# A change to a kernel

A Trainium2 kernel in raw Bass. Each change is traced through the code before it is run; then its result is given, and at the end why.

## The inputs

From the reference program:

~~~python
D_MODEL = 1024
BATCH = 1
SEQ = 256
DEPTH = 2
DEC_BATCH = 1
DEC_SEQ = 32
PAST_LEN = 256
CHUNK = 64
Q_BLOCK = 128
N_A_LAYERS = DEPTH // 2
N_B_LAYERS = DEPTH - N_A_LAYERS
MLA_HEADS = 12
QK_NOPE_DIM = 64
QK_ROPE_DIM = 32
V_HEAD_DIM = 64
Q_LORA = 384
KV_LORA = 256
ROPE_BASE = 10000.0
DIFF_HEADS = 6
DIFF_DIM = 64
MEM_LEN = 256
MEM_HEADS = 4
MEM_DIM = 64
MEM_WIDTH = MEM_HEADS * MEM_DIM
MAIN_WIDTH = MLA_HEADS * V_HEAD_DIM
MIX_WIDTH = MAIN_WIDTH + MEM_WIDTH
A_IN = Q_LORA + KV_LORA + QK_ROPE_DIM + MEM_WIDTH
B_Q = DIFF_HEADS * 2 * DIFF_DIM
B_IN = B_Q + MEM_WIDTH
B_V = DIFF_HEADS * 2 * DIFF_DIM
NUM_BUCKETS = 32
MAX_DISTANCE = 128
N_EXPERTS = 16
N_GROUPS = 4
EXPERTS_PER_GROUP = N_EXPERTS // N_GROUPS
TOP_K = 2
D_EXPERT = 512
DN_ALPHA = (2 * DEPTH) ** 0.25
DN_BETA = (8 * DEPTH) ** -0.25
EPS = 1e-6
kernel_name = 'yoco_mla_diffattn_grouped_moe_stream_step'
~~~

The reference program's inputs, by name, type and shape:

~~~text
x_prompt: float32 [1, 256, 1024]
x_sample: float32 [1, 32, 1024]
cache_mla_ckv: float32 [1, 1, 256, 256]
cache_mla_kpe: float32 [1, 1, 256, 32]
cache_diff_k: float32 [1, 256, 6, 2, 64]
cache_diff_v: float32 [1, 256, 6, 128]
cache_mem_k: float32 [2, 1, 256, 4, 64]
cache_mem_v: float32 [2, 1, 256, 4, 64]
mem_prompt: float32 [1, 256, 1024]
w_in_a: float32 [1, 1024, 928]
q_norm_g: float32 [1, 384]
kv_norm_g: float32 [1, 256]
w_uq: float32 [1, 384, 1152]
w_ukv: float32 [1, 256, 1536]
w_in_b: float32 [1, 1024, 1024]
w_kv_shared: float32 [1024, 1536]
lambda_q1: float32 [1, 64]
lambda_k1: float32 [1, 64]
lambda_q2: float32 [1, 64]
lambda_k2: float32 [1, 64]
diff_norm_g: float32 [1, 128]
rel_bias: float32 [32, 6]
w_mem_kv: float32 [2, 1024, 512]
w_out: float32 [2, 1024, 1024]
ln1_g: float32 [2, 1024]
ln1_b: float32 [2, 1024]
ln2_g: float32 [2, 1024]
ln2_b: float32 [2, 1024]
router_w: float32 [1024, 16]
router_bias: float32 [16]
expert_w_gate: float32 [2, 16, 1024, 512]
expert_w_up: float32 [2, 16, 1024, 512]
expert_w_down: float32 [2, 16, 512, 1024]
~~~

## The kernel

This version passes the check below. Parts that the changes do not touch are left out, as marked.

~~~python
import math
from contextlib import ExitStack
import numpy as np
import concourse.bass as bass
from concourse import mybir
F32 = mybir.dt.float32
I32 = mybir.dt.int32
BF16 = mybir.dt.bfloat16
U32 = mybir.dt.uint32
ALU = mybir.AluOpType
ACT = mybir.ActivationFunctionType
AX = mybir.AxisListType
D = 1024
SEQ, DEC, PAST, MEM = 256, 32, 256, 256
NT = SEQ + DEC
NK = SEQ + PAST + DEC
DEPTH = 2
CHUNK = 64
P = 128
KC = D // P
# ... lines 21 to 24 left out
BQ = BH * 2 * BD
# ... lines 26 to 29 left out
NE, NG, EPG, FE = 16, 4, 4, 512
# ... lines 31 to 35 left out
ALPHA = (2 * DEPTH) ** 0.25
# ... lines 37 to 39 left out
TOKS = [(0, P), (P, P), (2 * P, DEC)]
# ... lines 41 to 86 left out
def encoder_step(nc, ins, outs):
    ctx = ExitStack()
    with ctx:
        def sem(name):
            return ctx.enter_context(nc.semaphore(name))
        ARENA = 52900
        arena = ctx.enter_context(nc.sbuf_tensor("arena", [P, ARENA], F32))
# ... lines 94 to 96 left out
            def cut(self, *dims):
                n = int(np.prod(dims))
                v = arena[:, self.at:self.at + n]
                self.at += n
                assert self.at <= self.end, (self.at, self.end)
                if len(dims) == 2:
                    v = v.rearrange("p (a b) -> p a b", a=dims[0])
                elif len(dims) == 3:
                    v = v.rearrange("p (a b c) -> p a b c", a=dims[0], b=dims[1])
                return v
        SLOT = 4096
        base = Region(0)
        ring = [base.cut(SLOT) for _ in range(6)]
        x_tok = base.cut(3, D)
        x_feat = base.cut(KC, NT)
        const = base.cut(CONST_W)
        router_w = base.cut(KC, NE)
        router_b = base.cut(NE)
        g_q = base.cut(QL // P)
        g_kv = base.cut(KVL)
        g_diff = base.cut(2 * BD)
        eps_col = base.cut(1)
        lam_rows = base.cut(4, BD)
        lam_s = base.cut(8)
        map_coef = base.cut(1)
# ... lines 122 to 127 stand in the diff
        gates = base.cut(2, 3)
        flag = ctx.enter_context(nc.sbuf_tensor("flag", [1, 1], I32))
        starts = ctx.enter_context(nc.sbuf_tensor("starts", [1, PASSES * NE], I32))
        out_row = ctx.enter_context(nc.sbuf_tensor("out_row", [P, 2 * 3], U32))
# ... lines 132 to 134 left out
        ident, ones, tri = cst("ident"), cst("ones"), cst("tri")
        Z = base.at
# ... lines 137 to 139 left out
        ln_par = Region(Z + 3 * D).cut(2, D)
# ... lines 141 to 194 left out
        r_exp = zr.cut(48)
# ... lines 196 to 210 left out
        counts = zr.cut(64)
# ... lines 212 to 227 left out
        presets = sem("presets"); r_cleared = sem("r_cleared")
        w_in = {n: sem("w_" + n) for n in ("mem0", "mem1", "ina", "uq", "ukv", "out0", "kvs", "inb", "out1")}
        gu_in = [sem(f"gu_in{j}") for j in range(2)]
        dn_in = [sem(f"dn_in{j}") for j in range(2)]
        proj_ready = sem("proj_ready")
        evac = {"a": sem("evac_act"), "v": sem("evac_dve")}
        act_own = sem("act_own"); dve_own = sem("dve_own"); pool_own = sem("pool_own")
        kv_done = sem("kv_done")
        kpe_ready = sem("kpe_ready"); kpe_spread = sem("kpe_spread")
        cq_ready = sem("cq_ready"); kv_root = sem("kv_root")
        q_ready = sem("q_ready")
        scores_ready = sem("scores_ready"); stats_ready = sem("stats_ready"); exp_done = sem("exp_done")
        probs_ready = sem("probs_ready"); pt_ready = sem("pt_ready"); pt_copied = sem("pt_copied")
# ... lines 241 to 247 stand in the diff
        packed = [sem(f"packed{j}") for j in range(2)]
        xg_ready = [sem(f"xg_ready{j}") for j in range(2)]
        gu_ready = [sem(f"gu_ready{j}") for j in range(2)]
        sig_ready = [sem(f"sig_ready{j}") for j in range(2)]
# ... lines 252 to 254 left out
        y_ready = [sem(f"y_ready{j}") for j in range(2)]
# ... lines 256 to 258 left out
        back_in = [sem(f"back_in{t}") for t in range(3)]
        OV = ("ov_w", "ov_pk", "ov_xg", "ov_gu", "ov_sig", "ov_h", "ov_ht", "ov_htc", "ov_y", "ov_yc", "ov_st", "ov_dve")
        ov = [{n: sem(f"{n}_{l}") for n in OV} for l in range(DEPTH)]
        out_mem = sem("out_mem"); out_kv = sem("out_kv"); out_dk = sem("out_dk"); out_y = sem("out_y")
        RING0, RING = 5, 3
        stages = [
            ("bias", "v"), ("memx", "av" * 2), ("memkv", "av" * 2), ("x0", "vavav"), ("memt0", "av"),
# ... lines 266 to 275 stand in the diff
            job0[name] = len(order)
            order += who
        def emptied(n):
            return evac[order[n]], order[:n + 1].count(order[n])
        def ring_bank(n):
            return bank[RING0 + n % RING]
        def mine(name, who):
            a = job0[name]
            s = dict(stages)[name]
            return [(k, a + k) for k in range(len(s)) if s[k] == who]
        def job_end(name):
            return job0[name] + len(dict(stages)[name])
# ... lines 288 to 297 left out
        T_LAG, O_LAG = 2, 3
        w_mem = [ring[l][:, :].rearrange("p (k f) -> p k f", k=KC) for l in range(2)]
        w_ina = [ring[2 + i][:, 0:4 * A_IN].rearrange("p (k f) -> p k f", k=4) for i in range(2)]
# ... lines 301 to 308 stand in the diff
        def wait_if(eng, s, value):
            if not isinstance(value, int) or value > 0:
                eng.wait_ge(s, value)
        class Own:
            def __init__(self, eng, own):
                self.eng, self.own, self.n, self.last = eng, own, {}, None
            def __call__(self, ins, s=None):
                s = self.own if s is None else s
                self.n[s.name] = self.n.get(s.name, 0) + 1
                ins.then_inc(s, 1)
                self.last = (s, self.n[s.name])
            def settle(self):
                self.eng.wait_ge(*self.last)
        @block.sync
        def _(sp):
            sp.dma_start(x_tok[:, 0:2, :], ins["x_prompt"][0].rearrange("(t p) d -> p t d", p=P)).then_inc(x_in, 16)
            sp.wait_ge(x_cleared, 1)
            sp.dma_start(x_tok[0:DEC, 2, :], ins["x_sample"][0]).then_inc(x_in, 16)
            for l in range(2):
                sp.dma_start(w_mem[l], ins["w_mem_kv"][l].rearrange("(p k) f -> p k f", k=KC)).then_inc(w_in[f"mem{l}"], 16)
            ina = ins["w_in_a"][0].rearrange("(p k) f -> p k f", k=KC)
            for i in range(2):
                sp.dma_start(w_ina[i], ina[:, 4 * i:4 * i + 4, :]).then_inc(w_in["ina"], 16)
            sp.dma_start(w_ukv, ins["w_ukv"][0].rearrange("(k p) f -> p k f", p=P)).then_inc(w_in["ukv"], 16)
            sp.dma_start(w_uq, ins["w_uq"][0].rearrange("(k p) f -> p k f", p=P)).then_inc(w_in["uq"], 16)
            for n in range(job0["memkv"] + 2, job0["memkv"] + 4):
                sp.wait_ge(*emptied(n))
# ... lines 336 to 340 left out
            for o, c, w in (("ckv", 0, KVL), ("kpe", KVL, ROPE)):
                sp.dma_start(outs[f"new_mla_{o}_prompt"][0, 0].rearrange("(t p) f -> p t f", p=P),
                             ckv_new[:, 0:2, c:c + w]).then_inc(out_kv, 16)
                sp.dma_start(outs[f"new_mla_{o}_sample"][0, 0], ckv_new[0:DEC, 2, c:c + w]).then_inc(out_kv, 16)
            def half_loads(name, src, after):
                sp.wait_ge(proj_ready, job_end(after))
                v = src.rearrange("(p k) f -> p k f", k=KC)
                for i in range(2):
                    sp.dma_start(w_out[i], v[:, 4 * i:4 * i + 4, :]).then_inc(w_in[name], 16)
            def load_up(l, e, j, s):
                for u, name in enumerate(("expert_w_gate", "expert_w_up")):
                    src = ins[name][l][bass.ds(e, 1)].rearrange("o (p k) f -> (o p) k f", k=KC)
                    sp.dma_start(gu[j][:, u], src).then_inc(s, 16)
            def load_down(l, e, j, s):
                src = ins["expert_w_down"][l].rearrange("e (h p c) n -> e p h c n", h=2, c=2)
                for h in range(2):
                    sp.dma_start(dn[j][:, h], src[bass.ds(e, 1), :, h].rearrange("o p c n -> (o p) c n")).then_inc(s, 16)
            def experts(l, before_up0, before_down, before_up1):
                sp.wait_ge(proj_ready, job_end(before_up0))
                load_up(l, 0, 0, gu_in[0])
                sp.wait_ge(proj_ready, job_end(before_down))
                load_down(l, 0, 0, dn_in[0])
                load_down(l, 1, 1, dn_in[1])
                sp.wait_ge(proj_ready, job_end(before_up1))
                load_up(l, 1, 1, gu_in[1])
                with sp.Fori(1, NE // 2) as i:
                    for j in range(2):
                        sp.wait_ge(gu_ready[j], i + 8 * l)
# ... lines 369 to 374 stand in the diff
                with sp.If(more > 0):
                    load_up(l, 0, 0, ov[l]["ov_w"])
                    load_down(l, 0, 0, ov[l]["ov_w"])
                    with sp.Fori(1, NE) as e:
                        sp.wait_ge(ov[l]["ov_y"], (PASSES - 1) * e)
# ... lines 380 to 395 stand in the diff
            sp.wait_ge(out_mem, 64)
            for dst, src in ((mem_raw1[:, 0], outs["new_mem_k_prompt"][1, 0]), (mem_v1, outs["new_mem_v_prompt"][1, 0]),
                             (mem_raw1[:, 1], ins["cache_mem_k"][1, 0]), (smem_v1, ins["cache_mem_v"][1, 0])):
                sp.dma_start(dst, src.rearrange("(t p) h d -> p t (h d)", p=P)).then_inc(mem1_in, 16)
# ... lines 400 to 403 left out
                v = flat[heads, a:a + P * (BIAS_W - 1)].rearrange("h (q w) -> q h w", w=BIAS_W - 1)
                return v[0:rows, :, 0:cols]
            sp.dma_start(bias_p[:, :, 0:P], skewed(0, slice(0, BH), P, P)).then_inc(bias_p_in, 16)
# ... lines 407 to 424 stand in the diff
        def _(pe):
            mm, tr = nc.tensor.matmul, nc.tensor.transpose
            job = [0]
            def fill(name=None):
                n = job[0]
                if name:
                    assert job0[name] == n, (name, n, job0[name])
                if n >= RING:
                    pe.wait_ge(*emptied(n - RING))
# ... lines 434 to 448 stand in the diff
                    kind, h = steps[l][n]
                    if n >= 3:
                        pe.wait_ge(exp_done, s0 + n - 2)
# ... lines 452 to 454 left out
                    if kind == "mp":
                        r = slice(64 * (h % 2), 64 * (h % 2) + 64)
                        for qt in range(2):
                            last = mm(b[:, 256 * qt:256 * qt + 256], q[r, h // 2, P * qt:P * qt + P],
# ... lines 459 to 540 left out
                for n in range(NS[l] + O_LAG):
# ... lines 542 to 544 left out
                    if l == 1 and n == 5:
                        for k in range(RING):
                            pe.wait_ge(*emptied(job[0] - 1 - k))
# ... lines 548 to 553 left out
            def keys_queries(g):
                if g == 0:
                    pe.wait_ge(cq_ready, 1)
                for hh in range(4):
                    h = 4 * g + hh
                    for n in range(2):
# ... lines 560 to 563 left out
                        last.then_inc(proj_ready, 1)
                for hh in range(4):
# ... lines 566 to 570 left out
                    last.then_inc(proj_ready, 1)
                    pe.wait_ge(*emptied(job[0] - 1))
                    b = fill()
                    mm(b[NOPE:QKD, 0:NT], cst("rot", slice(NOPE, QKD)), q_feat[NOPE:QKD, hh, :], start=True, stop=True,
                       tile_position=(64, 64)).then_inc(proj_ready, 1)
            def project_out(l):
                pe.wait_ge(w_in[f"out{l}"], 32)
                for t, (a, n) in enumerate(TOKS[:2]):
                    for c in range(2):
                        b = fill(f"out{l}" if (t, c) == (0, 0) else None)
                        if (t, c) == (0, 0):
                            pe.wait_ge(*emptied(job0[f"out{l}"] - 1))
                            pe.wait_ge(*emptied(job0[f"out{l}"] - 2))
                        for k in range(KC):
# ... lines 585 to 591 stand in the diff
                                  w_out[k // 4][:, k % 4, D // 4 * c:D // 4 * (c + 1)],
# ... lines 593 to 606 stand in the diff
                    for u in range(t):
                        mm(b[0:n, NE * t:NE * (t + 1)], ones[:, 0:n], sel_any[:, NE * u:NE * (u + 1)],
                           start=u == 0, stop=False)
                    mm(b[0:n, NE * t:NE * (t + 1)], tri[0:n, 0:n], sel_any[0:n, NE * t:NE * (t + 1)],
                       start=t == 0, stop=True)
                for t, (a, n) in enumerate(TOKS):
                    last = mm(b[:, 3 * NE:4 * NE], ones[0:n, :], sel_any[0:n, NE * t:NE * (t + 1)],
                              start=t == 0, stop=t == 2)
                last.then_inc(proj_ready, 1)
# ... lines 616 to 641 left out
            def experts(l):
# ... lines 643 to 645 left out
                def up(i, j):
                    pe.wait_ge(gu_in[j], 32 * i + 256 * l + 32)
                    pe.wait_ge(xg_ready[j], i + 8 * l + 1)
                    expert_up(j).then_inc(gu_ready[j], 1)
                def down(i, j):
# ... lines 651 to 656 left out
                    expert_down(j).then_inc(y_ready[j], 1)
# ... lines 658 to 694 left out
            mm(b[0:BH, 0:BIAS_W], rel_tab[0:32, :], onehot[0:32, :], start=True, stop=True).then_inc(proj_ready, 1)
            pe.wait_ge(mem_in_s, 16)
            for t in range(2):
                for k0 in (0, 4):
# ... lines 699 to 701 left out
                    last.then_inc(proj_ready, 1)
            for l in range(2):
                pe.wait_ge(w_in[f"mem{l}"], 16)
                for t in range(2):
                    b = fill("memkv" if (l, t) == (0, 0) else None)
                    if (l, t) == (0, 0):
                        pe.wait_ge(*emptied(job0["memkv"] - 1))
                        pe.wait_ge(*emptied(job0["memkv"] - 2))
# ... lines 710 to 712 left out
                    last.then_inc(proj_ready, 1)
            pe.wait_ge(x_in, 32)
            to_features("x0", x_tok, None, 0)
            pe.wait_ge(*emptied(job0["memkv"] + 1))
            pe.wait_ge(*emptied(job0["memkv"]))
            pe.wait_ge(smem_in, 32)
            for s, src in enumerate((mem_k0[:, 0], smem_k0)):
# ... lines 720 to 723 left out
                last.then_inc(proj_ready, 1)
            pe.wait_ge(w_in["ina"], 32)
            pe.wait_ge(*emptied(job0["x0"] + 4))
            pe.wait_ge(*emptied(job0["x0"] + 3))
            for t, (a, n) in enumerate(TOKS):
# ... lines 729 to 732 left out
                last.then_inc(proj_ready, 1)
            for name, c0, cn in (("cq", 0, 3), ("qm", QL + KVL + ROPE, 2)):
                for c in range(cn):
# ... lines 736 to 739 left out
                    last.then_inc(proj_ready, 1)
            b = fill("cqss")
            pe.wait_ge(*emptied(job0["cq"] + 2))
            for c in range(3):
                last = mm(b[:, 0:NT], ones, cq_sq[:, c, :], start=c == 0, stop=c == 2)
            last.then_inc(proj_ready, 1)
# ... lines 746 to 748 left out
            for c in range(2):
# ... lines 750 to 752 left out
                last.then_inc(proj_ready, 1)
# ... lines 754 to 756 left out
            last.then_inc(proj_ready, 1)
# ... lines 758 to 761 left out
            last.then_inc(proj_ready, 1)
            b = fill()
            mm(b[NOPE:QKD, 0:DEC], ckv_new[0:DEC, 2, KVL:KVL + ROPE], ident[0:DEC, 0:DEC], start=True, stop=True,
               tile_position=(0, 64)).then_inc(proj_ready, 1)
            pe.wait_ge(w_in["ukv"], 16)
            pe.wait_ge(*emptied(job0["ckvt"] + 2))
            pe.wait_ge(*emptied(job0["ckvt"] + 1))
            for i, (a, n) in enumerate(KEYS):
                for c in range(2):
                    b = fill("v0" if (i, c) == (0, 0) else None)
                    for k in range(2):
                        wv = w_ukv[:, k, :].rearrange("p (h f) -> p h f", f=P)[:, 6 * c:6 * c + 6, NOPE:P]
                        last = mm(b[0:n, 0:384].rearrange("p (h f) -> p h f", f=VD), ckv_feat[:, k, a:a + n], wv,
                                  start=k == 0, stop=k == 1)
                    last.then_inc(proj_ready, 1)
            pe.wait_ge(w_in["uq"], 16)
# ... lines 778 to 784 stand in the diff
            pe.wait_ge(w_in["kvs"], 48)
            for t, (a, n) in enumerate(TOKS[:2]):
                for c in range(3):
                    b = fill("kvs" if (t, c) == (0, 0) else None)
                    if (t, c) == (0, 0):
                        pe.wait_ge(*emptied(job0["kvs"] - 1))
                        pe.wait_ge(*emptied(job0["kvs"] - 2))
                    for k in range(KC):
                        last = mm(b[0:n, :], x_feat[:, k, a:a + n], w_kvs[c][:, k, :], start=k == 0, stop=k == KC - 1)
                    last.then_inc(proj_ready, 1)
            b = fill()
# ... lines 796 to 801 left out
            last.then_inc(proj_ready, 1)
            pe.wait_ge(w_in["inb"], 32)
            for c in range(8):
# ... lines 805 to 808 left out
                last.then_inc(proj_ready, 1)
            pe.wait_ge(diff_in, 32)
            for h in range(BH):
                b = fill("kt1" if h == 0 else None)
                if h == 0:
                    for n in (job0["kvs"] + 4, job0["kvs"] + 6):
                        pe.wait_ge(*emptied(n))
                for i, (src, t) in enumerate(((k_new, 0), (k_new, 1), (k_past, 0), (k_past, 1))):
                    last = tr(b[:, P * i:P * i + P], src[:, t, P * h:P * h + P], ident)
                last.then_inc(proj_ready, 1)
            b = fill()
            for h in range(BH):
                last = tr(b[:, DEC * h:DEC * h + DEC], k_new[0:DEC, 2, P * h:P * h + P], ident[0:DEC, 0:DEC])
            last.then_inc(proj_ready, 1)
            pe.wait_ge(mem1_in, 64)
            for s in range(2):
                b = fill("memt1" if s == 0 else None)
                for c in range(2):
                    for t in range(2):
                        last = tr(b[:, MEM * c + P * t:MEM * c + P * t + P], mem_raw1[:, s, t, P * c:P * c + P], ident)
                last.then_inc(proj_ready, 1)
            for n in range(job0["memt1"] - 2, job0["memt1"] + 2):
                pe.wait_ge(*emptied(n))
# ... lines 832 to 838 stand in the diff
        def _(ac):
            own = Own(ac, act_own)
            f = nc.scalar.activation
            def jobs(name):
                for k, n in mine(name, "a"):
                    ac.wait_ge(proj_ready, n + 1)
                    yield k, ring_bank(n)
            def out_of(ins):
                own(ins, evac["a"])
            ac.dma_start(const, ins["constants"]).then_inc(const_in, 16)
            ac.dma_start(rel_tab[0:32, :], ins["rel_bias"]).then_inc(bias_in, 16)
            ac.dma_start(onehot[0:32, :], ins["bucket_onehot"]).then_inc(bias_in, 16)
            ac.dma_start(mem_in, ins["mem_prompt"][0].rearrange("(t p) d -> p t d", p=P)).then_inc(mem_in_s, 16)
            ac.dma_start(smem_k0, ins["cache_mem_k"][0, 0].rearrange("(t p) h d -> p t (h d)", p=P)).then_inc(smem_in, 16)
            ac.dma_start(smem_v, ins["cache_mem_v"][0, 0].rearrange("(t p) h d -> p t (h d)", p=P)).then_inc(smem_in, 16)
            ac.dma_start(router_w, ins["router_w"].rearrange("(p k) e -> p k e", k=KC)).then_inc(small_in, 16)
            ac.dma_start(router_b, ins["router_bias"].partition_broadcast(P)).then_inc(small_in, 16)
            with nc.allow_non_contiguous_dma(reason="384 gains onto partitions"):
                ac.dma_start(g_q, ins["q_norm_g"][0].rearrange("(c p) -> p c", p=P)).then_inc(small_in, 16)
            ac.dma_start(g_kv, ins["kv_norm_g"][0].partition_broadcast(P)).then_inc(small_in, 16)
            ac.dma_start(g_diff, ins["diff_norm_g"][0].partition_broadcast(P)).then_inc(small_in, 16)
            for i, name in enumerate(("lambda_q1", "lambda_k1", "lambda_q2", "lambda_k2")):
                ac.dma_start(lam_rows[:, i, :], ins[name][0].partition_broadcast(P)).then_inc(lam_in, 16)
            def copies(name, dst):
                for k, b in jobs(name):
                    d, s = dst(k, b)
                    out_of(nc.scalar.copy(d, s))
            def feat_dst(k, b):
                if k == 4:
                    return (x_feat[:, :, SEQ:NT], b[:, 0:KC * DEC].rearrange("p (k n) -> p k n", n=DEC))
                t, k0 = k // 2, 4 * (k % 2)
                return x_feat[:, k0:k0 + 4, P * t:P * t + P], b[:, :].rearrange("p (k n) -> p k n", n=P)
# ... lines 871 to 896 left out
            def attention(l):
                s0 = sum(NS[:l])
                def exps(n):
# ... lines 900 to 911 left out
                    elif kind == "dp":
                        for m in range(2):
                            for i, (a, z) in enumerate(SEGS[kind]):
                                c = 2 * i + m
                                last = f(prob1[:, n % 2, m, a:z], prob1[:, n % 2, m, a:z], ACT.Exp,
                                         bias=neg_max[:, n % 3, c:c + 1], accum_out=row_sum[:, n % 3, c:c + 1])
                                if (m, i) != (1, 1):
                                    own(last)
                    else:
                        nk = MEM if kind == "ms" else NSK
                        src = p[:, 0:nk] if kind == "ds" else b[:, 0:nk]
# ... lines 923 to 942 left out
            def keys_queries(g):
                for k, b in jobs(f"kq{g}"):
                    hh = k // 2 % 4
                    if k < 8:
# ... lines 947 to 955 stand in the diff
                return nc.scalar.copy(xg[:, j].rearrange("p k n -> p (k n)"), bank[5 + j][:, :])
            def experts(l):
                def take(i, j):
                    ac.wait_ge(packed[j], i + 8 * l + 1)
                    fill_xg(j).then_inc(xg_ready[j], 1)
                def gate(i, j):
                    ac.wait_ge(gu_ready[j], i + 8 * l + 1)
                    act_expert(j).then_inc(sig_ready[j], 1)
                def store(i, j):
                    at = i + 8 * l
                    wait_if(ac, y_stored[j], 32 * i + 256 * l)
                    ac.wait_ge(y_ready[j], at + 1)
# ... lines 968 to 990 left out
                with ac.If(more > 0):
# ... lines 992 to 994 left out
                    with ac.Fori(0, NE) as e:
                        with ac.Fori(0, PASSES - 1) as q:
# ... lines 997 to 1004 left out
                            for c in range(2):
                                ac.dma_start(y_dram[bass.ds(CAP * e + ROWS * q + ROWS, CAP), 512 * c:512 * c + 512],
                                             y_out[64 * c:64 * c + 64, 0, :]).then_inc(o["ov_st"], 16)
# ... lines 1008 to 1015 stand in the diff
                    out_of(f(r_exp[0:DEC, 2 * NE:3 * NE], b[0:DEC, 2 * NE:3 * NE], ACT.Exp, scale=-1.0))
                for t in range(3):
                    own(nc.scalar.copy(x_part[:, 0, t, :], x_tok[:, t, :]), part_ready)
                for t in range(3):
# ... lines 1020 to 1026 stand in the diff
            def kvs_dst(k, b):
                t, c = k // 3, k % 3
                n = TOKS[t][1]
                kt = (0, 1, 4)[t]
# ... lines 1031 to 1033 left out
            for k, b in jobs("kvs"):
# ... lines 1035 to 1050 left out
        def _(ve):
            own = Own(ve, dve_own)
            V = nc.vector
            tt, ts, stt, red = V.tensor_tensor, V.tensor_scalar, V.scalar_tensor_tensor, V.tensor_reduce
            def step(ins, s=None):
                own(ins, s)
                own.settle()
            def jobs(name):
                for k, n in mine(name, "v"):
                    ve.wait_ge(proj_ready, n + 1)
                    yield k, ring_bank(n)
            def out_of(ins):
                own(ins, evac["v"])
            def copies(name, dst):
                for k, b in jobs(name):
                    d, s = dst(k, b)
                    out_of(V.tensor_copy(d, s))
            def feat_dst(k, b):
                if k == 4:
                    return (x_feat[:, :, SEQ:NT], b[:, 0:KC * DEC].rearrange("p (k n) -> p k n", n=DEC))
                t, k0 = k // 2, 4 * (k % 2)
                return x_feat[:, k0:k0 + 4, P * t:P * t + P], b[:, :].rearrange("p (k n) -> p k n", n=P)
# ... lines 1073 to 1079 left out
            ve.wait_ge(evac["a"], order[:job0["memkv"] + 3].count("a"))
# ... lines 1081 to 1084 left out
            ve.wait_ge(lam_in, 64)
# ... lines 1086 to 1090 left out
            ve.wait_ge(small_in, 80)
            ve.wait_ge(kv_root, 1)
# ... lines 1093 to 1104 left out
            ve.wait_ge(*emptied(job0["cqss"]))
# ... lines 1106 to 1138 left out
            def attention(l):
                s0 = sum(NS[:l])
                def stats(n):
                    kind, h = steps[l][n]
                    ve.wait_ge(scores_ready, s0 + n + 1)
# ... lines 1144 to 1151 left out
                    elif kind == "dp":
                        if s0 + n >= 2:
                            ve.wait_ge(pt_ready, s0 + n - 1)
# ... lines 1155 to 1159 left out
                    elif kind == "ds":
                        if s0 + n >= 2:
                            ve.wait_ge(pt_ready, s0 + n - 1)
# ... lines 1163 to 1168 left out
                def post(n):
                    kind, h = steps[l][n]
                    own.settle()
                    ve.wait_ge(exp_done, s0 + n + 1)
# ... lines 1173 to 1193 left out
                def outputs(n):
                    kind, h = steps[l][n]
                    ve.wait_ge(o_ready, s0 + n + 1)
# ... lines 1197 to 1204 left out
                    else:
                        c = MAIN if kind == "ms" else 256 * h
                        own(V.tensor_copy(mix[0:DEC, 2, c:c + 256], b[0:DEC, 0:256]), o_copied)
                if l == 0:
                    ve.wait_ge(out_mem, 64)
                for n in range(NS[l] + O_LAG):
                    if l == 0 and n < NS[0] and n >= 5 and (n - 5) % 5 == 0:
                        if n == 5:
                            ve.wait_ge(kpe_spread, 1)
                        keys_queries((n - 5) // 5)
                    if n < NS[l]:
                        stats(n)
                    if 1 <= n <= NS[l]:
# ... lines 1218 to 1237 stand in the diff
                step(ts(score, r_exp, 1.0, None, ALU.add))
                step(V.reciprocal(score, score))
                step(tt(biased.rearrange("p (t e) -> p t e", e=NE), score.rearrange("p (t e) -> p t e", e=NE),
                        router_b.unsqueeze(1).broadcast_to([P, 3, NE]), ALU.add))
                def ranks(src, n, g, e, out):
                    v = src.rearrange("p (g e) -> p g e", e=4)
                    other, self_ = (v.unsqueeze(2).broadcast_to([P, n, 4, 4]), v.unsqueeze(3).broadcast_to([P, n, 4, 4]))
                    g4, e4 = (z.rearrange("p (g i j) -> p g i j", i=4, j=4) for z in (g, e))
                    own(tt(g4, other, self_, ALU.is_gt))
                    step(tt(e4, other, self_, ALU.is_equal))
# ... lines 1248 to 1298 left out
            def hidden(j, s, n, signal):
                ts(act[:, j, :], act[:, j, :], 1.0, None, ALU.add).then_inc(s, 1)
                ve.wait_ge(s, n + 1)
                V.reciprocal(act[:, j, :], act[:, j, :]).then_inc(s, 1)
                ve.wait_ge(s, n + 2)
                tt(act[:, j, :], act[:, j, :], bank[j][:, 0:256], ALU.mult).then_inc(s, 1)
                ve.wait_ge(s, n + 3)
                tt(hid[:, j, :], act[:, j, :], bank[j][:, 256:512], ALU.mult).then_inc(signal, 1)
            def hidden_t(j, signal):
                V.tensor_copy(hid_t[:, j].rearrange("p c n -> p (c n)"), bank[2][:, 0:256]).then_inc(signal, 1)
            def experts(l):
                def form(i, j):
                    ve.wait_ge(sig_ready[j], i + 8 * l + 1)
                    hidden(j, dve_moe, 6 * i + 3 * j + 48 * l, h_ready[j])
                def turned(i, j):
                    ve.wait_ge(ht_ready[j], i + 8 * l + 1)
                    hidden_t(j, ht_copied[j])
                def pair(i, last=False):
                    turned(i, 0)
                    form(i, 1)
                    turned(i, 1)
                    if not last:
                        form(i + 1, 0)
                form(0, 0)
                pair(0)
                with ve.Fori(1, NE // 2 - 1) as i:
                    pair(i)
                pair(NE // 2 - 1, last=True)
                ve.wait_ge(starts_ready, l + 1)
                more = ve.value_load(flag[0:1, 0:1], min_val=0, max_val=1)
                with ve.If(more > 0):
                    o = ov[l]
                    with ve.Fori(0, NE) as e:
                        with ve.Fori(0, PASSES - 1) as q:
                            n = (PASSES - 1) * e + q
                            ve.wait_ge(o["ov_sig"], n + 1)
                            hidden(0, o["ov_dve"], 3 * (PASSES - 1) * e + 3 * q, o["ov_h"])
                            ve.wait_ge(o["ov_ht"], n + 1)
# ... lines 1337 to 1366 stand in the diff
            after_attention(0)
            copies("x2", feat_dst)
            for k, b in jobs("kvs"):
                if k == 6:
                    for c in range(3):
                        for j in range(4):
                            at = 4 * P * c + P * j
                            dst = k_new[0:DEC, 2, at:at + P] if at < BQ else v_all[0:DEC, 4, at - BQ:at - BQ + P]
                            own(V.tensor_copy(dst, b[DEC * j:DEC * (j + 1), P * c:P * (c + 1)]),
                                evac["v"] if (c, j) == (2, 3) else None)
                    continue
# ... lines 1378 to 1395 left out
            ve.wait_ge(bias_p_in, 96)
            for c in (CHUNK, 384 - CHUNK):
                step(V.memset(bias_p[0:CHUNK, :, c:c + CHUNK], MASKED))
            ve.wait_ge(out_dk, 64)
# ... lines 1400 to 1406 left out
            ve.wait_ge(ss_root, 1)
# ... lines 1408 to 1415 left out
        def _(po):
# ... lines 1417 to 1421 left out
            for c, w, name in ((0, KVL, "ckv"), (KVL, ROPE, "kpe")):
                po.dma_start(ckv_past[:, :, c:c + w],
                             ins["cache_mla_" + name][0, 0].rearrange("(t p) f -> p t f", p=P)).then_inc(cache_in, 16)
            po.wait_ge(*emptied(job0["bias"]))
            po.dma_start(bias_dram, bias_row[0:BH, :].unsqueeze(1).broadcast_to([BH, BIAS_ROWS, BIAS_W])).then_inc(bias_out, 16)
            po.wait_ge(*emptied(job0["kpet"] + 1))
# ... lines 1428 to 1432 left out
            def ln_load(g, b, l):
                for i, name in enumerate((g, b)):
                    po.dma_start(ln_par[:, i, :], ins[name][l].partition_broadcast(P)).then_inc(ln_in, 16)
            def layer(l):
# ... lines 1437 to 1440 left out
                po.wait_ge(ln_done, 6 * l + 3)
# ... lines 1442 to 1469 left out
_OUTS = [("y_prompt", (1, SEQ, D)), ("y_sample", (1, DEC, D)),
# ... lines 1471 to 1475 left out
def kernel(**inputs):
# ... lines 1477 to 1481 left out
    arrays.update(constants=constants, bucket_onehot=onehot)
    arrays = {f"in_{name}": a for name, a in arrays.items()}
    ins = {name[3:]: nc.dram_tensor(name, a.shape, mybir.dt.from_np(a.dtype), kind="ExternalInput").ap()
           for name, a in arrays.items()}
    outs = {name: nc.dram_tensor(f"out_{name}", shape, F32, kind="ExternalOutput").ap() for name, shape in _OUTS}
# ... lines 1487 to 1489 left out
~~~

## The check

Each version is built for the chip and then run in the instruction-level simulator with its race detector on. The run must end, and the outputs must be finite and agree with the reference within bounds. A version can fail by a data race, a semaphore race, a deadlock, NaN or inf, wrong values, a read of memory that it has not written, or a refusal by the build. The simulator fills memory that was never written with NaN and refuses most reads of bytes that still belong to an earlier tile.

## Change 1, to the kernel above

~~~diff
--- before.py
+++ after.py
@@ -122,6 +122,7 @@
         bn = base.cut(3, 12)
         mean_var = base.cut(3, 2)
         rstd = base.cut(3, 1)
+        shift = base.cut(3, 1)
         neg_max = base.cut(3, 4)
         row_sum = base.cut(3, 4)
         row_inv = base.cut(3, 4)
@@ -241,7 +242,8 @@
         o_ready = sem("o_ready"); o_copied = sem("o_copied")
         lam_sum = sem("lam_sum"); lam_exp = sem("lam_exp")
         ss_ready = sem("ss_ready"); ss_root = sem("ss_root"); mix_ready = sem("mix_ready")
-        var_ready = sem("var_ready"); var_root = sem("var_root"); ln_done = sem("ln_done")
+        var_ready = sem("var_ready"); var_root = sem("var_root")
+        scale_ready = sem("scale_ready"); normed = sem("normed"); ln_done = sem("ln_done")
         r_expd = sem("r_expd"); sel_ready = sem("sel_ready")
         pick_ready = sem("pick_ready"); starts_ready = sem("starts_ready")
         part_ready = sem("part_ready"); rest_ready = sem("rest_ready")
@@ -266,10 +268,10 @@
             ("ckv", "aaa"), ("cq", "aaa"), ("qm", "av"), ("cqss", "a"), ("ckvt", "vav"), ("kpet", "vv"),
             ("v0", "av" * 5),
             ("kq0", "av" * 4 + "av" * 4), ("kq1", "av" * 4 + "av" * 4), ("kq2", "av" * 4 + "av" * 4),
-            ("mixt0", "avava"), ("out0", "v" * 5), ("x1", "avava"), ("logit0", "a"), ("rank0", "v"),
+            ("mixt0", "avava"), ("out0", "vvvv"), ("xa0", "av"), ("outs0", "v"), ("xb0", "av"), ("xc0", "a"), ("logit0", "a"), ("rank0", "v"),
             ("x2", "avava"),
             ("kvs", "av" * 3 + "v"), ("qd", "av" * 4), ("kt1", "vavavav"), ("memt1", "av"),
-            ("mixt1", "avava"), ("out1", "v" * 5), ("x3", "avava"), ("logit1", "a"), ("rank1", "v"),
+            ("mixt1", "avava"), ("out1", "vvvv"), ("xa1", "av"), ("outs1", "v"), ("xb1", "av"), ("xc1", "a"), ("logit1", "a"), ("rank1", "v"),
         ]
         job0, order = {}, ""
         for name, who in stages:
@@ -301,8 +303,8 @@
         w_uq = ring[4][:, 0:3 * AH * QKD].rearrange("p (k f) -> p k f", k=3)
         w_ukv = ring[5][:, 0:2 * AH * 128].rearrange("p (k f) -> p k f", k=2)
         w_out = [ring[2 + i][:, :].rearrange("p (k f) -> p k f", k=4) for i in range(2)]
-        w_kvs = [ring[i][:, :].rearrange("p (k f) -> p k f", k=KC) for i in (0, 1, 4)]
-        w_inb = w_out
+        w_kvs = [ring[i][:, :].rearrange("p (k f) -> p k f", k=KC) for i in (2, 3, 5)]
+        w_inb = [ring[i][:, :].rearrange("p (k f) -> p k f", k=4) for i in (0, 1)]
         gu = [arena[:, 2 * j * SLOT:2 * (j + 1) * SLOT].rearrange("p (u k f) -> p u k f", u=2, k=KC) for j in range(2)]
         dn = [ring[4 + j][:, :].rearrange("p (h c n) -> p h c n", h=2, c=2) for j in range(2)]
         block = ctx.enter_context(nc.Block())
@@ -369,6 +371,9 @@
                         load_up(l, 2 * i + j, j, gu_in[j])
                         sp.wait_ge(y_ready[j], i + 8 * l)
                         load_down(l, 2 * i + j, j, dn_in[j])
+                if l == 0:
+                    sp.wait_ge(gu_ready[1], 8)
+                    load_kvs(0)
                 sp.wait_ge(starts_ready, l + 1)
                 more = sp.value_load(flag[0:1, 0:1], min_val=0, max_val=1)
                 sp.wait_ge(y_ready[0], 8 * (l + 1))
@@ -380,16 +385,19 @@
                         load_up(l, e, 0, ov[l]["ov_w"])
                         load_down(l, e, 0, ov[l]["ov_w"])
                     sp.wait_ge(ov[l]["ov_y"], (PASSES - 1) * NE)
+            def load_kvs(c):
+                kvs = ins["w_kv_shared"].rearrange("(p k) f -> p k f", k=KC)
+                sp.dma_start(w_kvs[c], kvs[:, :, 512 * c:512 * (c + 1)]).then_inc(w_in["kvs"], 16)
             half_loads("out0", ins["w_out"][0], "qm")
-            experts(0, "memkv", "kq2", "out0")
-            kvs = ins["w_kv_shared"].rearrange("(p k) f -> p k f", k=KC)
-            for c in range(3):
-                sp.dma_start(w_kvs[c], kvs[:, :, 512 * c:512 * (c + 1)]).then_inc(w_in["kvs"], 16)
-            sp.wait_ge(gu_ready[1], 8)
+            experts(0, "memkv", "kq2", "outs0")
+            sp.wait_ge(y_ready[1], 8)
+            for t in range(3):
+                sp.wait_ge(back_in[t], 32)
+            for c in (1, 2):
+                load_kvs(c)
             inb = ins["w_in_b"][0].rearrange("(p k) f -> p k f", k=KC)
             for i in range(2):
                 sp.dma_start(w_inb[i], inb[:, 4 * i:4 * i + 4, :]).then_inc(w_in["inb"], 16)
-            sp.wait_ge(y_ready[1], 8)
             sp.wait_ge(ln_done, 6)
             sp.dma_start(k_past, ins["cache_diff_k"][0].rearrange("(t p) h m d -> p t (h m d)", p=P)).then_inc(diff_in, 16)
             sp.dma_start(v_all[:, 2:4, :], ins["cache_diff_v"][0].rearrange("(t p) h d -> p t (h d)", p=P)).then_inc(diff_in, 16)
@@ -407,18 +415,19 @@
             sp.dma_start(bias_p[:, :, P:3 * P], skewed(P, slice(0, BH), P, 2 * P)).then_inc(bias_p_in, 16)
             for j in range(4):
                 sp.dma_start(bias_s[32 * j:32 * j + 32], skewed(SEQ, slice(j // 2, BH, 2), DEC, NSK)).then_inc(bias_p_in, 16)
-            half_loads("out1", ins["w_out"][1], "qd")
+            half_loads("out1", ins["w_out"][1], "kvs")
             for n in range(job_end("kvs") - 2, job_end("kvs")):
                 sp.wait_ge(*emptied(n))
             for o, src, f in (("k", k_new, "(t p) h m d -> p t (h m d)"), ("v", v_all, "(t p) h d -> p t (h d)")):
                 sp.dma_start(outs[f"new_diff_{o}_prompt"][0].rearrange(f, p=P), src[:, 0:2, :]).then_inc(out_dk, 16)
                 t = 2 if o == "k" else 4
                 sp.dma_start(outs[f"new_diff_{o}_sample"][0].rearrange(f.replace("(t p)", "p").replace("p t", "p")), src[0:DEC, t, :]).then_inc(out_dk, 16)
-            experts(1, "kvs", "kvs", "out1")
-            sp.wait_ge(ln_done, 12)
-            sp.dma_start(outs["y_prompt"][0].rearrange("(t p) d -> p t d", p=P), x_tok[:, 0:2, :]).then_inc(out_y, 16)
-            sp.dma_start(outs["y_sample"][0], x_tok[0:DEC, 2, :]).then_inc(out_y, 16)
-            sp.wait_ge(out_y, 32)
+            experts(1, "qd", "kvs", "outs1")
+            for t, (a, n) in enumerate(TOKS):
+                sp.wait_ge(ln_done, 9 + t + 1)
+                dst = outs["y_prompt"][0, a:a + n] if t < 2 else outs["y_sample"][0]
+                sp.dma_start(dst, x_tok[0:n, t, :]).then_inc(out_y, 16)
+            sp.wait_ge(out_y, 48)
             sp.wait_ge(out_kv, 64)
             sp.wait_ge(out_dk, 64)
         @block.tensor
@@ -434,15 +443,18 @@
                 job[0] += 1
                 return ring_bank(n)
             def to_features(name, src, ready, before):
-                for t, (a, n) in enumerate(TOKS):
+                for t in range(3):
                     if ready is not None:
                         pe.wait_ge(ready, before + t + 1)
-                    per = 4 if t < 2 else 8
-                    for k0 in range(0, KC, per):
-                        b = fill(name if t == 0 and k0 == 0 else None)
-                        for k in range(per):
-                            last = tr(b[:, k * n:(k + 1) * n], src[0:n, t, k0 + k::KC], ident[0:n, 0:n])
-                        last.then_inc(proj_ready, 1)
+                    tile_to_features(name if t == 0 else None, src, t)
+            def tile_to_features(name, src, t):
+                n = TOKS[t][1]
+                per = 4 if t < 2 else 8
+                for k0 in range(0, KC, per):
+                    b = fill(name if k0 == 0 else None)
+                    for k in range(per):
+                        last = tr(b[:, k * n:(k + 1) * n], src[0:n, t, k0 + k::KC], ident[0:n, 0:n])
+                    last.then_inc(proj_ready, 1)
             def attention(l):
                 s0 = sum(NS[:l])
                 def scores(n):
@@ -585,7 +597,9 @@
                             last = mm(b[0:n, :], x_feat[:, k, a:a + n], w_out[k // 4][:, k % 4, 512 * c:512 * (c + 1)],
                                       start=k == 0, stop=k == KC - 1)
                         last.then_inc(proj_ready, 1)
-                b = fill()
+                pe.wait_ge(ln_done, 6 * l + 1)
+                tile_to_features(f"xa{l}", x_tok, 0)
+                b = fill(f"outs{l}")
                 for k in range(KC):
                     for c in range(4):
                         last = mm(b[DEC * c:DEC * (c + 1), 0:D // 4], x_feat[:, k, SEQ:NT],
@@ -593,14 +607,23 @@
                                   start=k == 0, stop=k == KC - 1, tile_position=(0, DEC * c))
                 last.then_inc(proj_ready, 1)
             def route(l):
+                pe.wait_ge(ln_done, 6 * l + 2)
+                tile_to_features(f"xb{l}", x_tok, 1)
+                def logits(b, tiles):
+                    for t in tiles:
+                        a, n = TOKS[t]
+                        for k in range(KC):
+                            last = mm(b[0:n, NE * t:NE * (t + 1)], x_feat[:, k, a:a + n], router_w[:, k, :],
+                                      start=k == 0, stop=k == KC - 1)
+                    return last
+                for n in range(2):
+                    pe.wait_ge(*emptied(job0[f"xb{l}"] + n))
+                logits(ring_bank(job0[f"logit{l}"]), (0, 1))
+                pe.wait_ge(ln_done, 6 * l + 3)
+                tile_to_features(f"xc{l}", x_tok, 2)
                 b = fill(f"logit{l}")
-                pe.wait_ge(*emptied(job0[f"logit{l}"] - 1))
-                pe.wait_ge(*emptied(job0[f"logit{l}"] - 2))
-                for t, (a, n) in enumerate(TOKS):
-                    for k in range(KC):
-                        last = mm(b[0:n, NE * t:NE * (t + 1)], x_feat[:, k, a:a + n], router_w[:, k, :],
-                                  start=k == 0, stop=k == KC - 1)
-                last.then_inc(proj_ready, 1)
+                pe.wait_ge(*emptied(job0[f"xc{l}"]))
+                logits(b, (2,)).then_inc(proj_ready, 1)
                 b = fill(f"rank{l}")
                 pe.wait_ge(sel_ready, l + 1)
                 for t, (a, n) in enumerate(TOKS):
@@ -778,7 +801,6 @@
             attention(0)
             to_features("mixt0", mix, mix_ready, 0)
             project_out(0)
-            to_features("x1", x_tok, ln_done, 0)
             route(0)
             experts(0)
             to_features("x2", x_tok, ln_done, 3)
@@ -832,7 +854,6 @@
             attention(1)
             to_features("mixt1", mix, mix_ready, 3)
             project_out(1)
-            to_features("x3", x_tok, ln_done, 6)
             route(1)
             experts(1)
         @block.scalar
@@ -947,9 +968,11 @@
                         out_of(nc.scalar.copy(k_feat[0:NOPE, g % 2, hh, 0:NK // 2], b[0:NOPE, 0:NK // 2]))
                     else:
                         out_of(nc.scalar.mul(q_feat[0:QKD, hh, :], b[0:QKD, 0:NT], QKD ** -0.5))
-            def roots(n):
-                ac.wait_ge(var_ready, n + 1)
-                own(f(rstd, mean_var[:, :, 1:2], ACT.Sqrt, bias=eps_col, scale=1.0), var_root)
+            def normalise(n, t):
+                ac.wait_ge(var_ready, 3 * n + t + 1)
+                own(f(rstd[:, t, :], mean_var[:, t, 1:2], ACT.Sqrt, bias=eps_col, scale=1.0), var_root)
+                ac.wait_ge(scale_ready, 3 * n + t + 1)
+                own(f(x_tok[:, t, :], x_tok[:, t, :], ACT.Identity, bias=shift[:, t, :], scale=rstd[:, t, :]), normed)
             def act_expert(j):
                 return f(act[:, j, :], bank[j][:, 0:256], ACT.Exp, scale=-1.0)
             def fill_xg(j):
@@ -1008,8 +1031,12 @@
                             ac.wait_ge(o["ov_st"], 32 * n + 32)
             def after_attention(l):
                 copies(f"mixt{l}", feat_dst)
-                roots(2 * l)
-                copies(f"x{2 * l + 1}", feat_dst)
+                normalise(2 * l, 0)
+                copies(f"xa{l}", feat_dst)
+                normalise(2 * l, 1)
+                normalise(2 * l, 2)
+                copies(f"xb{l}", lambda k, b: feat_dst(k + 2, b))
+                copies(f"xc{l}", lambda k, b: feat_dst(k + 4, b))
                 ac.wait_ge(r_cleared, l + 1)
                 for k, b in jobs(f"logit{l}"):
                     own(f(r_exp[:, 0:2 * NE], b[:, 0:2 * NE], ACT.Exp, scale=-1.0))
@@ -1020,7 +1047,8 @@
                     ac.wait_ge(rest_ready, 6 * l + t + 1)
                     own(nc.scalar.copy(x_part[:, 1, t, :], x_rest[:, t, :]), part_ready)
                 experts(l)
-                roots(2 * l + 1)
+                for t in range(3):
+                    normalise(2 * l + 1, t)
             attention(0)
             after_attention(0)
             copies("x2", feat_dst)
@@ -1218,20 +1246,21 @@
                         post(n - 1)
                     if n >= O_LAG:
                         outputs(n - O_LAG)
-            def layernorm(n, signal):
-                for t in range(3):
-                    for c in range(2):
-                        own(V.bn_stats(bn[:, t, 6 * c:6 * c + 6], x_tok[:, t, 512 * c:512 * c + 512]))
-                    own.settle()
-                    own(V.bn_aggr(mean_var[:, t, :], bn[:, t, :]), var_ready if t == 2 else None)
-                ve.wait_ge(var_root, n + 1)
-                step(V.reciprocal(rstd, rstd))
+            def ln_stats(n, t):
+                for c in range(2):
+                    own(V.bn_stats(bn[:, t, 6 * c:6 * c + 6], x_tok[:, t, 512 * c:512 * c + 512]))
+                own.settle()
+                own(V.bn_aggr(mean_var[:, t, :], bn[:, t, :]), var_ready)
+            def ln_scale(n, t):
+                ve.wait_ge(var_root, 3 * n + t + 1)
+                step(V.reciprocal(rstd[:, t, :], rstd[:, t, :]))
+                step(stt(shift[:, t, :], mean_var[:, t, 0:1], -1.0, rstd[:, t, :], ALU.mult, ALU.mult), scale_ready)
+            def ln_finish(n, t):
                 ve.wait_ge(ln_in, 32 * (n + 1))
-                for t in range(3):
-                    x = x_tok[:, t, :]
-                    step(ts(x, x, mean_var[:, t, 0:1], rstd[:, t, :], ALU.subtract, ALU.mult))
-                    step(tt(x, x, ln_par[:, 0, :], ALU.mult))
-                    step(tt(x, x, ln_par[:, 1, :], ALU.add), signal)
+                ve.wait_ge(normed, 3 * n + t + 1)
+                x = x_tok[:, t, :]
+                step(tt(x, x, ln_par[:, 0, :], ALU.mult))
+                step(tt(x, x, ln_par[:, 1, :], ALU.add), ln_done)
             def route(l):
                 for_rows = lambda v: v.rearrange("p (g e) -> p g e", e=EPG)
                 ve.wait_ge(*emptied(job0[f"logit{l}"]))
@@ -1337,30 +1366,49 @@
                             hidden_t(0, o["ov_htc"])
             def after_attention(l):
                 copies(f"mixt{l}", feat_dst)
+                own(V.memset(counts, 0.0))
+                step(V.memset(r_exp, 0.0), r_cleared)
                 for k, b in jobs(f"out{l}"):
-                    if k < 4:
-                        x = x_tok[:, k // 2, 512 * (k % 2):512 * (k % 2) + 512]
-                        out_of(stt(x, x, ALPHA, b[:, :], ALU.mult, ALU.add))
-                        continue
+                    t = k // 2
+                    x = x_tok[:, t, 512 * (k % 2):512 * (k % 2) + 512]
+                    out_of(stt(x, x, ALPHA, b[:, :], ALU.mult, ALU.add))
+                    if k % 2:
+                        own.settle()
+                        ln_stats(2 * l, t)
+                        ln_scale(2 * l, t)
+                        if t == 0:
+                            ln_finish(2 * l, 0)
+                copies(f"xa{l}", feat_dst)
+                ln_finish(2 * l, 1)
+                for k, b in jobs(f"outs{l}"):
                     for c in range(4):
                         x = x_tok[0:DEC, 2, D // 4 * c:D // 4 * (c + 1)]
                         own(stt(x, x, ALPHA, b[DEC * c:DEC * (c + 1), 0:D // 4], ALU.mult, ALU.add),
                             evac["v"] if c == 3 else None)
-                own(V.memset(counts, 0.0))
-                step(V.memset(r_exp, 0.0), r_cleared)
-                layernorm(2 * l, ln_done)
-                copies(f"x{2 * l + 1}", feat_dst)
+                own.settle()
+                ln_stats(2 * l, 2)
+                ln_scale(2 * l, 2)
+                copies(f"xb{l}", lambda k, b: feat_dst(k + 2, b))
+                ln_finish(2 * l, 2)
                 route(l)
                 experts(l)
                 for t in range(3):
                     own(ts(x_tok[:, t, :], x_tok[:, t, :], ALPHA, None, ALU.mult))
                 own.settle()
-                for t, (a, n) in enumerate(TOKS):
+                def combine(t):
+                    n = TOKS[t][1]
                     ve.wait_ge(back_in[t], 32 * (l + 1))
                     for s in range(2):
                         step(stt(x_tok[0:n, t, :], back[0:n, s, t, :], gates[0:n, s, t:t + 1], x_tok[0:n, t, :],
                                  ALU.mult, ALU.add))
-                layernorm(2 * l + 1, ln_done)
+                    ln_stats(2 * l + 1, t)
+                    ln_scale(2 * l + 1, t)
+                combine(0)
+                combine(1)
+                ln_finish(2 * l + 1, 0)
+                combine(2)
+                ln_finish(2 * l + 1, 1)
+                ln_finish(2 * l + 1, 2)
             attention(0)
             for t in range(3):
                 step(V.memset(bn[:, t, 0:1], 0.0), mix_ready)
~~~

### Trace

1. Hunks, in order.
 - SBUF: `shift = base.cut(3, 1)` adds 3 words per partition.
 - Semaphores: `scale_ready` and `normed` are new.
 - Stages: out/x1/logit/rank become out(4), xa(2), outs(1), xb(2), xc(1), logit, rank, per layer.
 - Slots: `w_kvs` moves from 0, 1, 4 to 2, 3, 5; `w_inb` from 2, 3 to 0, 1.
 - SP: `load_kvs(0)` moves inside `experts`, the other kvs loads wait on `back_in`, `after` names change, and y is stored per tile.
 - PE: `tile_to_features` is split out, small-tile projection follows xa, and logits for tiles 0 and 1 go early into the logit bank.
 - ACT: `normalise` replaces `roots`, writing `x_tok` in place.
 - DVE: layernorm is split into stats, scale and finish; the memsets of `counts` and `r_exp` move up.

2. Do job numbers still agree? Old: 5+5+1+1 = 12. New: 4+2+1+2+1+1+1 = 12. Let out start at J: out J..J+3, xa J+4 and J+5, outs J+6, xb J+7 and J+8, xc J+9, logit J+10, rank J+11. PE fills in exactly that order: `project_out` does out, xa, outs; `route` does xb, xc, logit, rank. The early logits raise no `proj_ready`. The evacuators match: xa and xb "av" through `copies` on both engines, xc "a" on ACT only, outs "v". `feat_dst(k + 2)` gives tile 1 with k0 0 or 4; `k + 4` gives 4, the sample tile. The numbering agrees.

3. Early logits: could they overwrite a bank still being read? Job J+10 has the bank of J+7, the first xb job. PE waits `emptied(job0[f"xb{l}"] + n)` for n = 0 and 1, so J+7 and J+8 are drained before the matmuls. xc uses J+9's bank and waits for J+6. Tile 2's logits then start a group in the same bank at columns 32..47. The Trainium skill's PSUM page says a starting matmul clears written bits and not data, and that only an open group is harmed; groups 0 and 1 have finished. ACT reads that bank only after `proj_ready` of J+10.

4. Are the x_feat reads ordered? Out matmuls read mix features of tiles 0 and 1. xa copies overwrite tile 0 only after transposes that follow every out matmul on PE, where matmuls complete in order. outs reads `SEQ:NT`, overwritten only by xc, later. Logits 0 and 1 need xa and xb: the cumulative "a" and "v" counts at J+7 and J+8 include xa. Tile 2 waits `emptied(job0[f"xc{l}"])`. Ordered.

5. Does the layernorm ring deadlock, for l = 0? DVE evacuates J and J+1, runs stats 0 (`var_ready` 1), and waits `var_root` 1. ACT, past mixt, takes the root, then waits `scale_ready` 1, which DVE's stt raises. ACT normalises (`normed` 1), and DVE finishes (`ln_done` 1). PE may now make xa; J+5 needs J+2 emptied, which DVE does next without needing xa. DVE then waits `var_root` 2; ACT must first copy J+4, whose transposes need only J+1 and `ln_done` 1. ACT then enters `normalise(0, 1)`. DVE copies J+5, finishes tile 1, and takes J+6, which PE fills after J+3 is emptied. Stats 2 meets `normalise(0, 2)`. ACT then copies J+7 and DVE copies J+8, DVE finishes tile 2 (`ln_done` 3), xc and logit follow. No cycle is present in this chain.

6. Second layernorm, n = 1: combine 0 raises `var_ready` 4, ACT's loop takes t = 0, 1, 2, and DVE's `ln_scale` order is 0, 1, 2. The finishes come after combine 1, combine 2 and the end, so `ln_done` rises as 4, 5, 6 for tiles 0, 1, 2. x2 waits 4, 5, 6. For l = 1, n = 2 and 3: `var_ready` 7..9 and 10..12; SP waits `ln_done` 10, 11, 12. Three stores give 48, as waited.

7. Data hazards on `rstd`, `shift`, `x_tok`. ACT writes `rstd[:, t, :]` after `bn_aggr`; DVE inverts after `var_root`, settles, writes `shift`, and signals. ACT then reads both. Its in-place write follows settled `bn_stats` reads, and DVE multiplies only after `normed`. The next overwrite of `rstd` comes after DVE passed that `normed`. In outs, three stts signal `dve_own` and only c == 3 signals `evac["v"]`; does `own.settle()` cover the others? VectorE is strict FIFO on the skill's PSUM page, so the completion waited for follows the three earlier ones. This closes on in-order completion.

8. Operand legality and values. `shift[:, t, :]` and `rstd[:, t, :]` are [P, 1]; the ScalarE page allows per-partition bias and scale. Value: x·rstd − mean·rstd is the old expression. Sample padding rows were cleared, so variance 0 gives rstd 1/sqrt(EPS) = 1000, finite.

9. Slot reuse, layer 0. gu[1] is slots 2 and 3; `load_kvs(0)` into 2 follows `gu_ready[1]` 8. The overflow path loads only gu[0] and dn[0], slots 0, 1, 4, so it misses slot 2. Slot 3 is covered by the same wait, slot 5 by `y_ready[1]` 8. `w_inb` in 0 and 1 follows `y_ready[0]` 8 and, on overflow, the final `ov_y`. The kvs count is still 48. Does `back_in` 32 need anything SP issues later? DVE waits the same 32 before the second layernorm, and kvs work comes only after it, so printed lines show no circle; the gathers' lines are left out.

10. Slot reuse, layer 1. out1 into 2 and 3 waits for kvs, which read slots 2, 3, 5. gu[0] waits for qd, the reader of slots 0 and 1. dn[0] and dn[1] wait for kvs. gu[1] waits for outs1, the last reader of `w_out`; layer 0 likewise names outs0. The moved names all close.

11. Moved memsets of `counts` and `r_exp`: they now precede the out jobs, while PE may still be transposing mix tile 2. Could they alias mix? `zr`'s start and mix's definition are left out. `ln_par` at `Z + 3 * D` fits a 3·D buffer at Z, but this is not settled. DVE has seen mixt job 3, so earlier attention matmuls are complete. The condition for loading `ln_par` is also unprinted; DVE still waits `ln_in`. The cuts in the arena grow by 12 bytes, the arena itself stays at `ARENA = 52900`, and the total of the cuts cannot be formed from the printed lines.

12. Weighing: no printed line yields a race, a cycle or a wrong value. The riskiest new access is the early logit write into J+10's bank, closed by `pe.wait_ge(*emptied(job0[f"xb{l}"] + n))`. The leftover risk is the unprinted placement of `r_exp` and `counts`. The forecast is a pass.

Verdict before the run: it passes the check (chance of passing: 82 in 100).

### Result

The version failed with a data race.

~~~text
RaceCondition: Single-core race (core 0)
READ(arena) without proper synchronization with prior op WRITE(arena) which is Activation instruction #239, but this READ is only synchronized with Activation instructions through #238. The current op is SDMA packets on HWDGE queue of SP (qSPDynamicHW) engines 0,1,2,3,4,5,6,7,8,9,10,11,12,13,14,15 (#101 on engine 0).
Prior Instruction I-4315 : ACT TensorCopy wait:S[proj_ready]>=115 out=[dt.float32@arena_set+33879:[[52900, 128], [1, 256]]] in=[dt.float32@bank5_set:[[512, 128], [1, 256]]]  update:S[act_own]++1
Current Instruction I-197 :  SP DMACopy wait:S[evac_dve]>=59 out=[dt.float32@out_new_diff_k_prompt_set:[[768, 128], [98304, 2], [1, 768]]] in=[dt.float32@arena_set+32599:[[52900, 128], [768, 2], [1, 768]]] queue=qSPDynamicHW mode=Copy oob_is_err=True cce_op=AluOpType.bypass single_packet=False ant_dge_precooked=True  update:S[out_dk]+=16
~~~

## Trying a fix

The SP store of `k_new` reads what ACT instruction #239 writes. The write starts at 33879 = 32599 + 768 + 512, so tile 1, column 512. Its `proj_ready` >= 115 names job 114, `kvs` job 4 of jobs 110 to 116. The loop before the stores takes jobs 115 and 116, both "v", hence `evac_dve` >= 59; filling them proves only jobs 112 and 113 emptied, not 114. The old `half_loads("out1", ..., "qd")` waited for later jobs, and the first `qd` fill needs job 114 emptied. The change to "kvs" removed that cover; step 10 checked only the slots. A repair must make SP wait for job 114's ACT evacuation. Widening the loop does so and keeps the early `out1` load. The `v_all` store has the same gap and the same cure.

~~~diff
--- before.py
+++ after.py
@@ -417,5 +417,5 @@
                 sp.dma_start(bias_s[32 * j:32 * j + 32], skewed(SEQ, slice(j // 2, BH, 2), DEC, NSK)).then_inc(bias_p_in, 16)
             half_loads("out1", ins["w_out"][1], "kvs")
-            for n in range(job_end("kvs") - 2, job_end("kvs")):
+            for n in range(job_end("kvs") - 3, job_end("kvs")):
                 sp.wait_ge(*emptied(n))
             for o, src, f in (("k", k_new, "(t p) h m d -> p t (h m d)"), ("v", v_all, "(t p) h d -> p t (h d)")):
~~~

The loop now also waits `evac_act` at job 114, which covers ACT's earlier jobs 110 and 112; the two DVE waits cover the rest. ACT reaches that copy without anything SP issues later, since the kvs and inb loads are already queued, so no circle arises. No space or count changes. The remaining risk is layer 1 after this point, with its early `w_out` load and unprinted buffer placement, though layer 0 ran the same normalisation and logit pattern. Chance of passing: 86 in 100.

The patched version passed the check.

The run confirms that the cause was right and that the layer 1 code behind it, which the first run did not reach, passes too; the patched version was not run on a chip. The patch cures the fault. Of its three waits, the one for job 115 adds nothing, since job 116 is a later DVE job. The early `out1` load stays, and nothing of the change is given up. That `v_all` had "the same gap" is only likely: the lines that place the prompt tiles are left out.

## Why change 1 failed

A wait covers an engine's last write only if it names that engine's semaphore or follows a chain of waits that does. Before the change, `half_loads` with `"qd"` gave SP that chain through PE's fills. A chip would be exposed too: the Trainium skill's architecture page says engines synchronise only through semaphores, so stale bytes could reach `new_diff_k_prompt` (not run).

The trace in hindsight. Step 10 went wrong. It concludes "The moved names all close", but it tested only slot reuse and did not ask what later on SP relied on the old wait for `"qd"`. The output stores just below, with their unchanged loop over `job_end("kvs") - 2`, were not visited. Step 12's "no printed line yields a race, a cycle or a wrong value" is false for the same reason, since that loop is printed in the diff.

The printed `kt1` code gives the hint: before PE reads `k_new` it waits for `for n in (job0["kvs"] + 4, job0["kvs"] + 6)`, one job of each evacuating engine.

One lesser point. Step 8's zero variance in the padding rows holds at most until the first `ln_finish` adds `ln_par[:, 1, :]` to all partitions of tile 2.

To carry over. When a wait on a queue is moved to an earlier event, list every later access on that queue which the old wait ordered transitively, and check for each producing engine that some remaining wait covers its last write. Two waits on the last two jobs cover both evacuators only if those jobs belong to different engines, or if a chain of waits behind them covers the other engine's last write.
